# Deferred sub-layer-norm queue of the differential-attention heads and its hand-over to the second output projection

A Trainium2 kernel in Tile, reviewed for correctness before it was run.

## The reference

~~~python
import math
import jax
import jax.numpy as jnp
from jax import lax
import numpy as np
D_MODEL = 1024
BATCH = 1
SEQ = 1024
DEPTH = 2
N_EVEN = (DEPTH + 1) // 2
N_ODD = DEPTH // 2
Q_BLOCK = 128
RMS_EPS = 1e-6
NEG_INF = -1e30
FOX_HEADS = 8
FOX_HEAD_DIM = 64
FOX_WIDTH = FOX_HEADS * FOX_HEAD_DIM
FORGET_BIAS_MEAN = 3.0
MLA_HEADS = 8
MLA_NOPE_DIM = 64
MLA_ROPE_DIM = 32
MLA_V_DIM = 64
MLA_Q_RANK = 384
MLA_KV_RANK = 256
ROPE_THETA = 10000.0
EVEN_IN_WIDTH = 3 * FOX_WIDTH + FOX_HEADS + MLA_Q_RANK + MLA_KV_RANK + MLA_ROPE_DIM
EVEN_MIX_WIDTH = FOX_WIDTH + MLA_HEADS * MLA_V_DIM
DIFF_HEADS = 8
DIFF_HEAD_DIM = 64
DIFF_V_DIM = 2 * DIFF_HEAD_DIM
ODD_IN_WIDTH = 4 * DIFF_HEADS * DIFF_HEAD_DIM + DIFF_HEADS * DIFF_V_DIM
ODD_MIX_WIDTH = DIFF_HEADS * DIFF_V_DIM
D_FF = 2816
CONV_WIDTH = 3
kernel_name = 'hybrid_fox_mla_diffattn_convffn_trunk'
def _rms_norm(x, g):
    xf = x.astype(jnp.float32)
    y = xf * lax.rsqrt(jnp.mean(xf * xf, axis=-1, keepdims=True) + RMS_EPS)
    return (y * g.astype(jnp.float32)).astype(x.dtype)
def _rope_tables(seq, dim, dtype):
    inv = ROPE_THETA ** (-jnp.arange(0, dim, 2, dtype=jnp.float32) / dim)
    ang = jnp.arange(seq, dtype=jnp.float32)[:, None] * inv[None, :]
    return jnp.cos(ang).astype(dtype), jnp.sin(ang).astype(dtype)
def _apply_rope(x, cos, sin):
    x1, x2 = jnp.split(x, 2, axis=-1)
    return jnp.concatenate([x1 * cos - x2 * sin, x1 * sin + x2 * cos], axis=-1)
def _alibi_slopes(n):
    return 2.0 ** (-8.0 * jnp.arange(1, n + 1, dtype=jnp.float32) / n)
def _causal_mask(s0, seq):
    qpos = s0 + jnp.arange(Q_BLOCK)
    kpos = jnp.arange(seq)
    return qpos[:, None] >= kpos[None, :], (qpos[:, None] - kpos[None, :]).astype(jnp.float32)
def _merge_blocks(o):
    o = jnp.moveaxis(o, 0, 1)
    return o.reshape(o.shape[0], -1, o.shape[3] * o.shape[4])
def _fox_attention(q, k, v, log_f):
    seq, dh = q.shape[1], q.shape[3]
    c = jnp.cumsum(log_f, axis=1).transpose(0, 2, 1)
    scale = dh ** -0.5
    def block(i):
        s0 = i * Q_BLOCK
        qb = lax.dynamic_slice_in_dim(q, s0, Q_BLOCK, axis=1)
        cq = lax.dynamic_slice_in_dim(c, s0, Q_BLOCK, axis=2)
        mask, _ = _causal_mask(s0, seq)
        logits = jnp.einsum('bqhd,bkhd->bhqk', qb, k).astype(jnp.float32) * scale
        logits = logits + cq[..., :, None] - c[..., None, :]
        logits = jnp.where(mask, logits, NEG_INF)
        p = jax.nn.softmax(logits, axis=-1).astype(v.dtype)
        return jnp.einsum('bhqk,bkhd->bqhd', p, v)
    return _merge_blocks(lax.map(block, jnp.arange(seq // Q_BLOCK)))
def _mla_attention(q_nope, q_rope, k_nope, k_rope, v):
    seq = q_nope.shape[1]
    scale = (MLA_NOPE_DIM + MLA_ROPE_DIM) ** -0.5
    def block(i):
        s0 = i * Q_BLOCK
        qn = lax.dynamic_slice_in_dim(q_nope, s0, Q_BLOCK, axis=1)
        qr = lax.dynamic_slice_in_dim(q_rope, s0, Q_BLOCK, axis=1)
        mask, _ = _causal_mask(s0, seq)
        logits = (jnp.einsum('bqhd,bkhd->bhqk', qn, k_nope)
                  + jnp.einsum('bqhr,bkr->bhqk', qr, k_rope)).astype(jnp.float32) * scale
        logits = jnp.where(mask, logits, NEG_INF)
        p = jax.nn.softmax(logits, axis=-1).astype(v.dtype)
        return jnp.einsum('bhqk,bkhd->bqhd', p, v)
    return _merge_blocks(lax.map(block, jnp.arange(seq // Q_BLOCK)))
def _diff_attention(q1, q2, k1, k2, v, lam, slopes):
    seq, dh = q1.shape[1], q1.shape[3]
    scale = dh ** -0.5
    def block(i):
        s0 = i * Q_BLOCK
        q1b = lax.dynamic_slice_in_dim(q1, s0, Q_BLOCK, axis=1)
        q2b = lax.dynamic_slice_in_dim(q2, s0, Q_BLOCK, axis=1)
        mask, dist = _causal_mask(s0, seq)
        alibi = -slopes[:, None, None] * dist[None]
        l1 = jnp.einsum('bqhd,bkhd->bhqk', q1b, k1).astype(jnp.float32) * scale + alibi
        l2 = jnp.einsum('bqhd,bkhd->bhqk', q2b, k2).astype(jnp.float32) * scale + alibi
        p = (jax.nn.softmax(jnp.where(mask, l1, NEG_INF), axis=-1)
             - lam * jax.nn.softmax(jnp.where(mask, l2, NEG_INF), axis=-1)).astype(v.dtype)
        return jnp.einsum('bhqk,bkhd->bqhd', p, v)
    return _merge_blocks(lax.map(block, jnp.arange(seq // Q_BLOCK)))
def _even_mixer(h, w_in, b_forget, q_norm, w_uq, kv_norm, w_ukv, w_out, cos, sin):
    bsz, seq, _ = h.shape
    proj = h @ w_in
    cuts = np.cumsum([FOX_WIDTH, FOX_WIDTH, FOX_WIDTH, FOX_HEADS, MLA_Q_RANK, MLA_KV_RANK]).tolist()
    fq, fk, fv, fg, c_q, c_kv, k_r = jnp.split(proj, cuts, axis=-1)
    shp = (bsz, seq, FOX_HEADS, FOX_HEAD_DIM)
    log_f = jax.nn.log_sigmoid((fg + b_forget).astype(jnp.float32))
    fox_out = _fox_attention(fq.reshape(shp), fk.reshape(shp), fv.reshape(shp), log_f)
    q = (_rms_norm(c_q, q_norm) @ w_uq).reshape(bsz, seq, MLA_HEADS, MLA_NOPE_DIM + MLA_ROPE_DIM)
    q_nope, q_rope = jnp.split(q, [MLA_NOPE_DIM], axis=-1)
    q_rope = _apply_rope(q_rope, cos[:, None, :], sin[:, None, :])
    kv = (_rms_norm(c_kv, kv_norm) @ w_ukv).reshape(bsz, seq, MLA_HEADS, MLA_NOPE_DIM + MLA_V_DIM)
    k_nope, v = jnp.split(kv, [MLA_NOPE_DIM], axis=-1)
    k_rope = _apply_rope(k_r, cos, sin)
    mla_out = _mla_attention(q_nope, q_rope, k_nope, k_rope, v)
    return jnp.concatenate([fox_out, mla_out], axis=-1) @ w_out
def _odd_mixer(h, w_in, lq1, lk1, lq2, lk2, subln, w_out, slopes, lambda_init):
    bsz, seq, _ = h.shape
    qk_w = DIFF_HEADS * 2 * DIFF_HEAD_DIM
    q, k, v = jnp.split(h @ w_in, [qk_w, 2 * qk_w], axis=-1)
    q = q.reshape(bsz, seq, DIFF_HEADS, 2, DIFF_HEAD_DIM)
    k = k.reshape(bsz, seq, DIFF_HEADS, 2, DIFF_HEAD_DIM)
    v = v.reshape(bsz, seq, DIFF_HEADS, DIFF_V_DIM)
    f32 = jnp.float32
    lam = (jnp.exp(jnp.sum(lq1.astype(f32) * lk1.astype(f32)))
           - jnp.exp(jnp.sum(lq2.astype(f32) * lk2.astype(f32))) + lambda_init)
    o = _diff_attention(q[..., 0, :], q[..., 1, :], k[..., 0, :], k[..., 1, :], v, lam, slopes)
    o = o.reshape(bsz, seq, DIFF_HEADS, DIFF_V_DIM)
    o = _rms_norm(o, subln) * (1.0 - lambda_init)
    return o.reshape(bsz, seq, ODD_MIX_WIDTH) @ w_out
def _causal_dwconv(a, w, b):
    seq = a.shape[1]
    ap = jnp.pad(a, ((0, 0), (CONV_WIDTH - 1, 0), (0, 0)))
    out = b
    for tap in range(CONV_WIDTH):
        out = out + ap[:, tap:tap + seq] * w[tap]
    return out
def _conv_ffn(h, w_up, conv_w, conv_b, w_down):
    gate, val = jnp.split(h @ w_up, [D_FF], axis=-1)
    act = jax.nn.gelu(_causal_dwconv(gate, conv_w, conv_b), approximate=True)
    return (act * val) @ w_down
def setup_inputs(seed: int = 0) -> dict:
    key = jax.random.key(seed)
    ks = jax.random.split(key, 23)
    f32 = jnp.float32
    def nrm(k, shape, scale):
        return jax.random.normal(k, shape, f32) * scale
    def gain(k, shape):
        return 1.0 + nrm(k, shape, 0.1)
    return {
        'x': nrm(ks[0], (BATCH, SEQ, D_MODEL), 1.0),
        'norm_mix_pre': gain(ks[1], (DEPTH, D_MODEL)),
        'norm_mix_post': gain(ks[2], (DEPTH, D_MODEL)),
        'norm_ffn_pre': gain(ks[3], (DEPTH, D_MODEL)),
        'norm_ffn_post': gain(ks[4], (DEPTH, D_MODEL)),
        'even_w_in': nrm(ks[5], (N_EVEN, D_MODEL, EVEN_IN_WIDTH), D_MODEL ** -0.5),
        'even_b_forget': FORGET_BIAS_MEAN + nrm(ks[6], (N_EVEN, FOX_HEADS), 0.5),
        'even_q_norm': gain(ks[7], (N_EVEN, MLA_Q_RANK)),
        'even_w_uq': nrm(ks[8], (N_EVEN, MLA_Q_RANK, MLA_HEADS * (MLA_NOPE_DIM + MLA_ROPE_DIM)), MLA_Q_RANK ** -0.5),
        'even_kv_norm': gain(ks[9], (N_EVEN, MLA_KV_RANK)),
        'even_w_ukv': nrm(ks[10], (N_EVEN, MLA_KV_RANK, MLA_HEADS * (MLA_NOPE_DIM + MLA_V_DIM)), MLA_KV_RANK ** -0.5),
        'even_w_out': nrm(ks[11], (N_EVEN, EVEN_MIX_WIDTH, D_MODEL), EVEN_MIX_WIDTH ** -0.5),
        'odd_w_in': nrm(ks[12], (N_ODD, D_MODEL, ODD_IN_WIDTH), D_MODEL ** -0.5),
        'odd_lambda_q1': nrm(ks[13], (N_ODD, DIFF_HEAD_DIM), 0.1),
        'odd_lambda_k1': nrm(ks[14], (N_ODD, DIFF_HEAD_DIM), 0.1),
        'odd_lambda_q2': nrm(ks[15], (N_ODD, DIFF_HEAD_DIM), 0.1),
        'odd_lambda_k2': nrm(ks[16], (N_ODD, DIFF_HEAD_DIM), 0.1),
        'odd_subln': gain(ks[17], (N_ODD, DIFF_V_DIM)),
        'odd_w_out': nrm(ks[18], (N_ODD, ODD_MIX_WIDTH, D_MODEL), ODD_MIX_WIDTH ** -0.5),
        'ffn_w_up': nrm(ks[19], (DEPTH, D_MODEL, 2 * D_FF), D_MODEL ** -0.5),
        'ffn_conv_w': nrm(ks[20], (DEPTH, CONV_WIDTH, D_FF), CONV_WIDTH ** -0.5),
        'ffn_conv_b': nrm(ks[21], (DEPTH, D_FF), 0.02),
        'ffn_w_down': nrm(ks[22], (DEPTH, D_FF, D_MODEL), D_FF ** -0.5),
    }
def reference(x, norm_mix_pre, norm_mix_post, norm_ffn_pre, norm_ffn_post,
              even_w_in, even_b_forget, even_q_norm, even_w_uq, even_kv_norm, even_w_ukv, even_w_out,
              odd_w_in, odd_lambda_q1, odd_lambda_k1, odd_lambda_q2, odd_lambda_k2, odd_subln, odd_w_out,
              ffn_w_up, ffn_conv_w, ffn_conv_b, ffn_w_down):
    cos, sin = _rope_tables(x.shape[1], MLA_ROPE_DIM, x.dtype)
    slopes = _alibi_slopes(DIFF_HEADS)
    for layer in range(DEPTH):
        i = layer // 2
        h = _rms_norm(x, norm_mix_pre[layer])
        if layer % 2 == 0:
            m = _even_mixer(h, even_w_in[i], even_b_forget[i], even_q_norm[i], even_w_uq[i],
                            even_kv_norm[i], even_w_ukv[i], even_w_out[i], cos, sin)
        else:
            lambda_init = 0.8 - 0.6 * math.exp(-0.3 * layer)
            m = _odd_mixer(h, odd_w_in[i], odd_lambda_q1[i], odd_lambda_k1[i], odd_lambda_q2[i],
                           odd_lambda_k2[i], odd_subln[i], odd_w_out[i], slopes, lambda_init)
        x = x + _rms_norm(m, norm_mix_post[layer])
        h = _rms_norm(x, norm_ffn_pre[layer])
        f = _conv_ffn(h, ffn_w_up[layer], ffn_conv_w[layer], ffn_conv_b[layer], ffn_w_down[layer])
        x = x + _rms_norm(f, norm_ffn_post[layer])
    return x
_drawn_inputs = setup_inputs
def setup_inputs(seed=0):
    import zlib
    import numpy as np
    out = dict(_drawn_inputs(seed))
    spreads = {}
    factors = {'odd_lambda_k1': 2.951, 'ffn_conv_b': 3.415, 'odd_lambda_k2': 3.269}
    for name, (base, spread) in spreads.items():
        noise = np.random.default_rng([zlib.crc32(name.encode()), seed]).standard_normal(out[name].shape)
        drawn = base * np.exp(spread * noise) if base else spread * noise
        out[name] = jnp.asarray(drawn.astype(out[name].dtype))
    for name, factor in factors.items():
        out[name] = (out[name] * factor).astype(out[name].dtype)
    return out
~~~

## The kernel before

This version produced NaN or inf:

~~~text
NonfiniteError: oT1_101 has 16384 nan elements, 25%
~~~

Parts that the change does not touch are left out, as marked.

~~~python
import math
from contextlib import ExitStack
from itertools import chain
import concourse.bass as bass
import concourse.tile as tile
from concourse import mybir
from concourse.masks import make_identity
from concourse._compat import with_exitstack
F32 = mybir.dt.float32
F32R = mybir.dt.float32r
I32 = mybir.dt.int32
BF16 = mybir.dt.bfloat16
AF = mybir.ActivationFunctionType
ALU = mybir.AluOpType
PSUM = bass.MemoryType.PSUM
DRAM = bass.MemoryType.DRAM
P = 128
S = 1024
D = 1024
KT = 8
FF = 2816
NF = 22
NP = 11
TAIL = 5
FOX_DENSE = (21, 21, 16, 16, 21, 21, 5, 13)
DIFF_DENSE = (29, 31, 28, 32, 30, 30, 28, 25)
GRAIN = 1
LAG = 8
NA = 2
PP = 1
WU = 16
VB = ("mm", "mm", "S", "S") * 2
LV = 1
AH = (1, 1)
VT = "Q"
SB = 4
P2T = "mm"
MLA_DENSE = (8, 8, 6, 6, 6, 7, 18, 18)
HALF = 512
EPS = 1e-6
BIG = 3.0e38
LAMBDA_INIT = 0.8 - 0.6 * math.exp(-0.3)
MLA_SCALE = 96.0 ** -0.5
C_CW = 0
C_CB = 132
C_SUB = 176
C_QN = 177
C_KVN = 180
C_BF = 182
NCOL = 183
# ... lines 51 to 53 left out
def trunk(ctx: ExitStack, tc: tile.TileContext, a: dict):
    nc = tc.nc
    sb = ctx.enter_context(tc.tile_pool(name="sb", bufs=1))
    ps = ctx.enter_context(tc.tile_pool(name="ps", bufs=1, space=PSUM))
    dr = ctx.enter_context(tc.tile_pool(name="dr", bufs=1, space=DRAM))
    BUFS = dict(X=14, Q=18, T=6, raw=2, WL=8)
    SHAPE = dict(X=[P, 4, HALF], Q=[P, HALF], T=[P, 1024], raw=[P, 1024], WL=[P, HALF])
# ... lines 61 to 64 left out
    def buf(tag, name):
        return sb.tile(SHAPE[tag], F32, tag=tag, name=nm(name), bufs=BUFS[tag])
    PB = dict(S=2, mm=2, tr=3, pv=1)
    def bank(tag, n=HALF):
        return ps.tile([P, n], F32, tag=tag, name=nm("ps" + tag), bufs=PB[tag])
    def small(n, tag, bufs=SB):
        return sb.tile([P, n], F32, tag=tag, name=nm(tag), bufs=bufs)
    def ostage(name, n=256, bufs=1):
        return sb.tile([P, n], F32, tag="os" + name, name=nm("os" + name), bufs=bufs)
    ident = sb.tile([P, P], F32, tag="ident", name="ident")
    make_identity(nc, ident)
    ones = sb.tile([P, P], F32, tag="ones", name="ones")
    nc.vector.memset(ones, 1.0)
    epsc = sb.tile([P, 1], F32, tag="eps", name="eps")
    nc.vector.memset(epsc, EPS)
    cols = sb.tile([P, NCOL], F32, tag="cols", name="cols")
    maskd = sb.tile([P, P], F32, tag="maskd", name="maskd")
    warm = sb.tile([P, 1], F32, tag="warm", name="warm")
# ... lines 83 to 86 left out
    xd = [a["x"]] + [dr.tile([S, D], F32, tag=f"xd{i}", name=f"xd{i}") for i in range(3)] + [a["out"]]
    cn_d = dr.tile([5, P, S], F32, tag="cn_d", name="cn_d")
    kr_d = dr.tile([2, 32, S], F32, tag="kr_d", name="kr_d")
    cr_d = dr.tile([2, S], F32, tag="cr_d", name="cr_d")
    ck_d = dr.tile([8, S], F32, tag="ck_d", name="ck_d")
    oT_d = [dr.tile([2, 8, P, S], F32, tag=f"oT{i}", name=f"oT{i}") for i in range(2)]
    u_d = [{n: dr.tile([NP, P, HALF], F32, tag=f"u{n}{i}", name=f"u{n}{i}") for n in ("A11", "A12", "A22", "S1", "S2", "S3", "S4")}
# ... lines 94 to 109 left out
    def mm3(out, prods, first, last):
        n = len(prods)
        for j, (l, r) in enumerate(prods):
# ... lines 113 to 115 left out
            if pace["after"] is not None:
                tc.add_manual_dep(ins, pace["after"].name, behind, reason="pace")
# ... lines 118 to 253 left out
    def scores(prods, i, t, bias, scale=-1.0, diag=None):
        W = (i + 1) * P
# ... lines 256 to 278 left out
    PTQ = {i: sb.tile([P, HALF], F32, tag=f"pt{i}", name=f"pt{i}") for i in range(2)}
# ... lines 280 to 444 left out
    def ffn_up(layer, H):
        prepped = {}
        def prep(f):
# ... lines 448 to 452 left out
            A = {}
# ... lines 454 to 477 left out
        def run_a(f):
            A = prepped[f]
            return prod("S", A["S4"], H["B22"]), prod("tr", A["S3"], H["T3"])
        def run_b(f, p3, p7):
            A = prepped.pop(f)
# ... lines 483 to 539 left out
        for i, f in enumerate(order):
            for g in order[:NA] if i == 0 else order[max(i, NA):i + 1]:
                if g not in pa:
                    pa[g] = run_a(g)
            y[f] = run_b(f, *pa.pop(f))
            if i % 2:
                spill(f - NP, y.pop(f - NP), y.pop(f))
            if i + 2 < NF:
                prep(order[i + 2])
    def ffn_down(layer, fin_e, fin_a, fin_b):
# ... lines 550 to 574 left out
        def prod(an, bn, tags, between=(), tail=0):
# ... lines 576 to 582 left out
            for g0 in range(0, NP, 2):
# ... lines 584 to 600 left out
                if between:
                    between.pop(0)()
            for mt in range(4):
                for g, t in held:
# ... lines 605 to 736 left out
    def fox_head(h, r):
# ... lines 738 to 740 left out
        for j in (3, 2, 1, 0):
            pts = []
            for i in (2 * j, 2 * j + 1):
                W = (i + 1) * P
# ... lines 745 to 795 left out
    def mla_v(g):
        wvm = wload(a["ukv_v"][g], 512)
        if True:
            for half in range(2):
                V = buf("X", "Vm")
# ... lines 801 to 848 left out
    def mla_head(h, r):
        K = 96 if h % 2 == 0 else 128
        done = 0.0
        for j in (3, 2, 1, 0):
            pts = []
            for i in (2 * j, 2 * j + 1):
                W = (i + 1) * P
                t = buf("T", "t")
                qs = slice((i % 4) * P, (i % 4 + 1) * P)
                mn = scores(lambda half, w: hl(tuple(x[:K, qs] for x in r["q"][i // 4]), tuple(x[:K, :w] for x in r["k"][half])),
                            i, t, tmask[:, (7 - i) * P:], -MLA_SCALE)
                li = softmax_exp(t, W, mn)
                nc.gpsimd.tensor_scalar(t[:, :W], t[:, :W], li, 1.0, ALU.mult, ALU.mult)
                pts.append(t)
                done += W / 9216
                yield done
            done = yield from pv64(pts, 2 * j, vblk(vm, h), h % 2, oT_d[0], 4 + h // 2, done)
    part = {}
    dense = chain(named("v1", mla_v(1)), *(named(f"m{p}", mla_qk(p)) for p in range(1, 4)),
                  out_first(a["e_out"], oT_d[0], part))
    ready.add("m0")
    for h in range(8):
        until(dense, f"m{h // 2}", *(["v1"] if h == 4 else []))
        weave(mla_head(h, mqk[h // 2][h % 2]), dense, MLA_DENSE[h])
    def mixer_end(layer, w_src, oT, part, rest=None):
        B, xqs, sse = {}, {}, {}
        gq = buf("X", "gains").rearrange("p (j a) c -> p j (a c)", j=2)
        gpost = gain_bc(a["g_mix_post"][layer], gq[:, 0, :])
        gpre = gain_bc(a["g_ffn_pre"][layer], gq[:, 1, :])
        def fin_0(m):
            xqs[m] = xq_pair("T")
            x_load(m, 2 * layer, xqs[m])
        def fin_e(m, n, src):
            sse[m] = post_early(n, src, gpost, xqs[m][1][:, :HALF])
        def fin_a(m, n, late, early):
            post_late(m, n, late, sse[m], early, gpost, 2 * layer, xqs[m], PP)
            pre_norm_a(xqs[m], gpre)
        def fin_b(m):
            pre_norm_b(xqs.pop(m), ffn_in_evac(B, m))
        up = ffn_up(layer, B)
        out_second(w_src, oT, part, fin_0, fin_e, fin_a, fin_b, lambda n: next(up), rest)
        ffn_in_sums(B)
        run(up)
    def ffn_end(layer, last):
        hT = {}
        gq = buf("X", "gains").rearrange("p (j a) c -> p j (a c)", j=2)
        gpost = gain_bc(a["g_ffn_post"][layer], gq[:, 0, :])
        gpre = None if last else gain_bc(a["g_mix_pre"][layer + 1], gq[:, 1, :])
        xqs, sse = {}, {}
        def fin_e(m, n, src):
            sse[m] = post_early(n, src, gpost, ostage("o", bufs=2).bitcast(BF16))
        def fin_a(m, n, late, early):
            xqs[m] = xq_pair("X")
            x_load(m, 2 * layer + 1, xqs[m])
            post_late(m, n, late, sse[m], early, gpost, 2 * layer + 1, xqs[m], last, last)
            if not last:
                pre_norm_a(xqs[m], gpre)
        def fin_b(m):
            if not last:
                pre_norm_b(xqs.pop(m), hT_evac(hT, m))
        ffn_down(layer, fin_e, fin_a, fin_b)
        return hT
    run(dense)
    mixer_end(0, a["e_out"], oT_d[0], part)
    hT = ffn_end(0, False)
    lv = buf("T", "lv")
    nc.sync.dma_start(lv[:, 0:256], a["lamv"].partition_broadcast(P))
    ls = sb.tile([P, 4], F32, tag="ls", name="ls")
    for j in range(2):
        nc.vector.tensor_tensor(lv[:, 256 + 64 * j:320 + 64 * j], lv[:, 128 * j:128 * j + 64], lv[:, 128 * j + 64:128 * j + 128], ALU.mult)
        nc.vector.tensor_reduce(ls[:, j:j + 1], lv[:, 256 + 64 * j:320 + 64 * j], mybir.AxisListType.X, ALU.add)
    nc.scalar.activation(ls[:, 0:2], ls[:, 0:2], AF.Exp)
    nc.vector.tensor_tensor(ls[:, 2:3], ls[:, 1:2], ls[:, 0:1], ALU.subtract)
    nc.vector.tensor_scalar(ls[:, 2:3], ls[:, 2:3], -LAMBDA_INIT, None, ALU.add)
    nlam = ls[:, 2:3]
    nc.vector.tensor_scalar(ls[:, 3:4], cols[:, C_SUB:C_SUB + 1], 1.0 - LAMBDA_INIT, None, ALU.mult)
    subg = ls[:, 3:4]
    def diff_v(gr, tag="WL"):
        wv = []
        for kp in range(2):
            wv += wload(a["oin_v"][gr, kp], 1024, tag)
        V = dv[gr]
        for half in (0, 1):
            v = V[half] = buf("X", "vd")
            for mp in range(2):
                o = bank("mm")
                for mi in range(2):
                    ms = slice((2 * mp + mi) * P, (2 * mp + mi + 1) * P)
                    for k in range(KT):
                        wk = tuple(t[:, (k % 2) * 256:(k % 2 + 1) * 256] for t in wv[k // 2])
                        mm3(o[:, mi * 256:(mi + 1) * 256], hl(hk(hT, half, k, ms), wk), k == 0, k == KT - 1)
                        if k % (2 * GRAIN) == 2 * GRAIN - 1 and (mi == 0 or k < KT - 1):
                            yield
                ov = o.rearrange("p (m c) -> p m c", m=2)
                hi, lo = v[:, 2 * mp:2 * mp + 2, 0:256], v[:, 2 * mp:2 * mp + 2, 256:512]
                nc.scalar.copy(R(hi), ov)
                nc.vector.tensor_tensor(R(lo), ov, hi, ALU.subtract)
                if mp:
                    ready.add((gr, half))
                yield
    dv = [{} for _ in range(4)]
    dqk = [[] for _ in range(8)]
    diff_qk = lambda h: qk_pair(dqk[h], a["oin_T"][h], a["oin_T"][8 + h], hT, 0.125 * 2.0 ** (h + 1),
                               *([] if h else [(("q", 0), ("k", 0), ("q", 1), ("k", 1))]))
    def sub_a(h, halves, l):
        n = len(halves)
        sc = bank(SUBB, 4 * n)
        for i, half in enumerate(halves):
            for c in range(2):
                sq = ostage("hl"[c])
                nc.scalar.activation(sq, osub[:, half, c * 256:(c + 1) * 256], AF.Square)
                for m in range(2):
                    b = 4 * i + 2 * c + m
                    nc.tensor.matmul(sc[:, b:b + 1], sq[:, m * P:(m + 1) * P], ones[:, 0:1], start=True, stop=True)
        r, rhl = small(8, "r8", 2)[:, :4 * n], small(16, "rhl", 2)
        rh, rl = rhl[:, :4 * n], rhl[:, 8:8 + 4 * n]
        l = l[:, 4 * halves[0]:4 * halves[0] + 4 * n]
        nc.vector.scalar_tensor_tensor(l, l, EPS, l, ALU.mult, ALU.mult)
        rstd_newton(sc, 1.0 / P, r, l)
        nc.vector.tensor_copy(R(rh), r)
        nc.vector.tensor_tensor(rl, r, rh, ALU.subtract)
        return [lambda i=i, half=half: sub_b(h, half, osub[:, half, :], rh[:, 4 * i:4 * i + 4], rl[:, 4 * i:4 * i + 4])
                for i, half in enumerate(halves)]
    def sub_b(h, half, o, rh, rl):
        eng = nc.vector if h == 7 and LV else nc.gpsimd
        for c in range(2):
            dh, dl = ostage("h"), ostage("l")
            for m in range(2):
                ms, mc = slice(m * P, (m + 1) * P), slice(2 * c + m, 2 * c + m + 1)
                eng.tensor_scalar(R(dh[:, ms]), ident, rh[:, mc], 1.0, ALU.mult, ALU.mult)
                eng.tensor_scalar(R(dl[:, ms]), ident, rl[:, mc], 1.0, ALU.mult, ALU.mult)
            rb = bank(SUBB, 256)
            nc.tensor.matmul(rb, ones_r, R(dh), start=True, stop=False)
            nc.tensor.matmul(rb, ones_r, R(dl), start=False, stop=True)
            oc = o[:, c * 256:(c + 1) * 256]
            nc.vector.scalar_tensor_tensor(oc, oc, subg, rb, ALU.mult, ALU.mult)
            oh, ol = ostage("o", bufs=2), ostage("o", bufs=2)
            split(oc, oh, ol, eng)
            qs = slice(half * HALF + c * 256, half * HALF + (c + 1) * 256)
            nc.sync.dma_start(oT_d[1][0, h, :, qs], oh)
            nc.sync.dma_start(oT_d[1][1, h, :, qs], ol)
    def diff_head(h, maps, V, pend):
        hc = (h % 2) * P
        done, l1s = 0.0, small(8, "l1", 2)
        for j in (3, 2, 1, 0):
            i0 = 2 * j
            pts = []
            for i in (i0, i0 + 1):
                W = (i + 1) * P
                lc = l1s[:, i:i + 1]
                es = []
                for r in maps:
                    t = buf("T", "t")
                    mn = scores(lambda half, w: qk2(r, i, half, w), i, t, dist[:, (7 - i) * P:], -(2.0 ** -(h + 1)))
                    rs = softmax_exp(t, W, mn, None if es else lc)
                    es.append(t)
                    done += W / 18432
                    if len(es) < 2:
                        yield done
                f = small(1, "f")
                nc.vector.tensor_scalar(f, rs, lc, nlam, ALU.mult, ALU.mult)
                nc.vector.scalar_tensor_tensor(es[0][:, :W], es[1][:, :W], f, es[0][:, :W], ALU.mult, ALU.add)
                pts.append(es[0])
                yield done
            if pend:
                pend[:0] = pend.pop(0)() or []
            ov = bank("pv", 256)
            nb = i0 + 2
            for kb in range(0, nb, 2):
                for (b, hi, lo, c0) in p_transpose(pts, i0, kb):
                    v = V[b // 4][:, b % 4, :]
                    mm3(ov[:, c0:256], hl((v[:, hc:hc + P], v[:, 256 + hc:256 + hc + P]), (hi, lo)), b == 0, b == nb - 1)
                    done += (256 - c0) / 9216
                if kb + 2 < nb:
                    yield done
            o = osub[:, j // 2, :]
            nc.scalar.copy(o[:, (j % 2) * 256:(j % 2 + 1) * 256], ov)
            if h == 7 and j % 2 == 0:
                pend.append(lambda half=j // 2: sub_a(h, [half], l1s))
            elif j == 0:
                pend.append(lambda: sub_a(h, [0, 1], l1s))
            yield done
    values, maps = diff_v(0, VT), diff_qk(0)
    while (0, 0) not in ready:
        next(values)
    while not dqk[0] or 0 not in dqk[0][0]["k"]:
        next(maps)
    run(values)
    run(maps)
    PTQ["t"] = buf("X", "ptq")
    misc = buf("X", "distq")
    dist = misc[:, 0:2, :].rearrange("p a c -> p (a c)")
    osub = misc[:, 2:4, :]
    nc.sync.dma_start(dist, a["dist"])
    pend = []
    SUBB = "tr"
    part = {}
    dense = chain(*(named(f"d{n}", diff_qk(n)) if n < 8 else named(f"v{n - 8}", diff_v(n - 8)) for n in (1, 9, 2, 3, 10, 4, 5, 11, 6, 7)),
                  out_first(a["o_out"], oT_d[1], part))
    ready.update(("d0", "v0"))
    for h in range(8):
        until(dense, f"d{h}", f"v{h // 2}")
        weave(diff_head(h, dqk[h], dv[h // 2], pend), dense, DIFF_DENSE[h])
    def rest():
        while pend:
            pend[:0] = pend.pop(0)() or []
    run(dense)
    mixer_end(1, a["o_out"], oT_d[1], part, rest)
    ffn_end(1, True)
def _layout(inp):
    import numpy as np
    f = np.float32
    c = np.ascontiguousarray
    def tiles(w, n, width=128):
        k = w.shape[0] // 128
        return c(w.reshape(k, 128, n, width).transpose(2, 1, 0, 3))
    def rows(w, per):
        k = w.shape[0] // 128
        return c(w.reshape(k // per, per, 128, w.shape[1]).transpose(0, 2, 1, 3))
    o = {}
    o["x"] = c(inp["x"].reshape(S, D))
    for name, src in (("g_mix_pre", "norm_mix_pre"), ("g_mix_post", "norm_mix_post"),
                      ("g_ffn_pre", "norm_ffn_pre"), ("g_ffn_post", "norm_ffn_post")):
        o[name] = c(inp[src])
    w = inp["even_w_in"][0]
    o["ein_T"] = tiles(np.concatenate([w[:, :1024], w[:, 1544:2184]], 1), 13).reshape(13, 128, 1024)
    kr = w[:, 2184:2216]
    misc = np.concatenate([kr, kr[:, 16:], kr[:, :16], w[:, 1536:1544]], 1)
    o["ein_misc"] = c(misc.reshape(8, 128, 72).transpose(1, 0, 2)).reshape(128, 576)
    o["ein_v"] = rows(w[:, 1024:1536], 2).reshape(4, 128, 1024)
    uq = inp["even_w_uq"][0].reshape(384, 8, 96)
    uq = np.concatenate([uq[:, :, :64].reshape(384, 512), uq[:, :, 64:80].reshape(384, 128), uq[:, :, 80:].reshape(384, 128)], 1)
    o["uq"] = tiles(uq, 6).reshape(6, 128, 384)
    ukv = inp["even_w_ukv"][0].reshape(256, 8, 128)
    o["ukv_k"] = tiles(c(ukv[:, :, :64]).reshape(256, 512), 4).reshape(4, 128, 256)
    o["ukv_v"] = tiles(c(ukv[:, :, 64:]).reshape(256, 512), 2, 256).reshape(2, 128, 512)
    o["e_out"] = c(inp["even_w_out"][0]).reshape(8, 128, 1024)
    o["o_out"] = c(inp["odd_w_out"][0]).reshape(8, 128, 1024)
    w = inp["odd_w_in"][0]
    o["oin_T"] = tiles(w[:, :2048], 16).reshape(16, 128, 1024)
    v = w[:, 2048:].reshape(2, 4, 128, 4, 256)
    o["oin_v"] = c(v.transpose(3, 0, 2, 1, 4)).reshape(4, 2, 128, 1024)
    up = inp["ffn_w_up"].reshape(2, 8, 128, 2, NF, 128)
    o["ffn_up"] = c(up.transpose(0, 4, 3, 2, 1, 5)).reshape(2, NF, 2, 128, 1024)
    o["ffn_down"] = c(inp["ffn_w_down"].reshape(2, NF, 128, 1024))
    cols = np.zeros((128, NCOL), f)
    cols[:, C_CW:C_CW + 132] = inp["ffn_conv_w"].reshape(2, 3, NF, 128).transpose(3, 0, 1, 2).reshape(128, 132)
    cols[:, C_CB:C_CB + 44] = inp["ffn_conv_b"].reshape(2, NF, 128).transpose(2, 0, 1).reshape(128, 44)
    cols[:, C_SUB] = inp["odd_subln"][0]
    cols[:, C_QN:C_QN + 3] = inp["even_q_norm"][0].reshape(3, 128).T
    cols[:, C_KVN:C_KVN + 2] = inp["even_kv_norm"][0].reshape(2, 128).T
    cols[:8, C_BF] = inp["even_b_forget"][0]
    o["cols"] = cols
    o["lamv"] = c(np.concatenate([inp["odd_lambda_q1"][0], inp["odd_lambda_k1"][0], inp["odd_lambda_q2"][0], inp["odd_lambda_k2"][0]]))
    inv = (f(10000.0) ** (-np.arange(0, 32, 2, dtype=f) / f(32))).astype(f)
    ang = (np.arange(S, dtype=f)[:, None] * inv[None, :]).astype(f)
    cos, sin = np.cos(ang).astype(f).T, np.sin(ang).astype(f).T
    o["rope_q"] = c(np.stack([np.tile(cos, (8, 1)), np.tile(sin, (8, 1))]))
    o["rope_k"] = c(np.concatenate([cos, cos, -sin, sin]))
    p_, j_ = np.arange(128)[:, None], np.arange(1024)[None, :]
    dist = (p_ + 896 - j_).astype(f)
    o["tmask"] = np.where(dist >= 0, f(0), f(-1e30)).astype(f)
    o["maskd"] = c(o["tmask"][:, 896:])
    o["dist"] = np.where(dist >= 0, -dist, f(-1e30)).astype(f)
    return o
def kernel(**inputs):
    import numpy as _np
    import concourse.bacc as _bacc
    import concourse.tile as _tile
    from concourse import mybir as _mybir
    from concourse.bass_utils import run_bass_kernel_spmd as _run
    lay = _layout({k: _np.asarray(v) for k, v in inputs.items()})
    nc = _bacc.Bacc("TRN2", target_bir_lowering=False, num_devices=1)
    arrays, args = {}, {}
    for name, arr in lay.items():
        arrays[f"in_{name}_dram"] = arr
        args[name] = nc.dram_tensor(f"in_{name}_dram", arr.shape, _mybir.dt.from_np(arr.dtype), kind="ExternalInput").ap()
    args["out"] = nc.dram_tensor("out_0_dram", (S, D), _mybir.dt.float32, kind="ExternalOutput").ap()
    with _tile.TileContext(nc, schedule_with_timeline_sim=True, auto_bufs=True) as tc:
        trunk(tc, args)
    r = _run(nc, [arrays], core_ids=[0])
    return r.results[0]["out_0_dram"].reshape(1, S, D)
~~~

## The change

The per-head RMS norm of the differential attention is deferred through the list `pend`. `sub_a` computes the row statistics, `sub_b` applies them and stores one half of the sequence to `oT_d[1]`, and one queued item is issued per query group of the following head. The change issues one more item right after the last head, so that the upper half of head 7 is stored before the second output projection begins to load it. `rest` still drains what remains, which is the lower half of head 7.

~~~diff
--- before.py
+++ after.py
@@ -1048,8 +1048,9 @@
     ready.update(("d0", "v0"))
     for h in range(8):
         until(dense, f"d{h}", f"v{h // 2}")
         weave(diff_head(h, dqk[h], dv[h // 2], pend), dense, DIFF_DENSE[h])
+    pend.pop(0)()
     def rest():
         while pend:
             pend[:0] = pend.pop(0)() or []
     run(dense)
~~~

## The check

The check is the build for the chip, then a run in the instruction-level simulator with its race detector on. The run must end, and the outputs must be finite and agree with the reference within bounds. The ways it can end:

A. it passes
B. a data race: two accesses to the same memory (SBUF, PSUM or DRAM) that nothing orders, a PSUM bank conflict among them
C. a semaphore race: a wait that different increments can meet, or an increment or clear that is not ordered with a wait and can change what the wait sees
D. deadlock or hang: instructions wait on each other for ever, whether the build finds the cycle, the simulator stops, or the run times out
E. NaN or inf turns up in an output or on the way
F. wrong values: finite, but they differ from the reference by more than the check allows
G. a read of memory that was never written or still holds another tile's data, or an access out of bounds
H. the build refuses the kernel: no space, an operand or instruction that the hardware rules do not allow, or a check of the builder such as low-precision accumulation
I. the chip stops the program with an error

## The review, before the run

**The failure before the change.** The failing read of `oT1` has 65536 elements with 25% NaN. That fits a load of four heads by 128 tokens in which one head was never stored.

Trace `pend` through head 7, which is entered with [a6]:
- j=3 runs a6 and leaves [b6 half 0, b6 half 1].
- j=2 runs b6 half 0, then appends a7[1].
- j=1 runs b6 half 1.
- j=0 runs a7[1], which puts b7 half 1 in front, then appends a7[0].

The list after the loop is [b7 half 1, a7[0]].

**The added line.** `pend.pop(0)()` runs b7 half 1. Its return value is None, so no closure is lost. `rest` then runs a7[0] and the b7 half 0 it returns. Every head and half is now stored once. Head 7 queues half 1 first, which suggests that `out_second` loads the upper tokens before calling `rest`. That body is not shown, so some risk of the same NaN remains.

**Lifetime of `osub` (least trusted).** `osub = misc[:, 2:4, :]` is [128, 2, 512], which holds 1024 queries of a single head. There is no second buffer.

Each query group writes `o = osub[:, j // 2, :]` through `nc.scalar.copy(o[:, (j % 2) * 256:(j % 2 + 1) * 256], ov)`. Half 1 is therefore rewritten at j=3 and j=2, and half 0 at j=1 and j=0. The pop `if pend: pend[:0] = pend.pop(0)() or []` runs once per j, before that group's copy.

For head h+1, with [a_h] pending:
- j=3: a_h reads both halves of head h, which is correct. The copy then puts head h+1 into half 1, columns 256:512.
- j=2: b_h half 0 runs. Half 0 still belongs to head h, so this is correct. The copy then puts head h+1 into half 1, columns 0:256.
- j=1: b_h half 1 runs. All of `osub[:, 1, :]` now belongs to head h+1.

So b_h half 1 multiplies head h+1's data by head h's `rb` and `subg`. It stores the result at `oT_d[1][0, h, :, 512:1024]` and the matching low part. Because `oc` is scaled in place, head h+1's own half 1 is also spoiled before a_{h+1} squares it.

This happens for h = 0 to 6. Head 7 half 1 has already been scaled by b6 half 1, so `subg` is applied to it twice. Tokens 512 to 1023 of layer 1 get wrong mixer input in every head.

The scheduler keeps this program order as ordinary dependencies on `misc`, so no race is reported. The numbers are finite, since attention outputs are multiplied by another head's finite factors. The post norm and residual carry an error of order one into `out`, far outside any fp32 bound. Draining all three items before the j=3 copy would avoid it. The added line does not touch this order.

**Checked and found safe.**
- `l1` has two slots. Head h's tile is last read by a_h at j=3 of head h+1, or at `rest` for head 7.
- `r8` and `rhl` have two slots. b_h half 1 uses `rhl` at j=1, before the second following `sub_a`.
- The column sums in `sc` are independent single matmuls with `start=True` in one bank. The Trainium skill's page "PSUM — Partial Sum Buffer" says such a start clears the written bits and not the data, so neighbouring columns survive.
- The GpSimd operands in `sub_b` (`ident`, `rh`, `rl`, `dh`, `dl`, `oc`, `oh`, `ol`) are in SBUF. The PSUM tile `rb` is read by `nc.vector`.
- The extra pop takes a `tr` bank and `osh`/`osl`/`oso` slots as the pops inside the heads do, and it adds no new holding pattern.
- The `oT_d[1]` stores and later loads are tracked through the DRAM tile.
- The lambdas capture each generator's own `h`, and `half` and `i` are bound as defaults.

Chances: A 5%, B 1%, C 0%, D 2%, E 8%, F 82%, G 1%, H 1%, I 0%.

Forecast: F.

## The result

The version gave wrong values.

~~~text
output 0 (1, 1024, 1024): relative error 5.286e-01 (under 2e-2 is asked for); farthest at (0, 682, 324): -0.2340390682220459 for 8.560905456542969
~~~

## The repair

A later version passed the same check. Against the failing version:

~~~diff
--- before.py
+++ after.py
@@ -962,19 +962,19 @@
                     nc.tensor.matmul(sc[:, b:b + 1], sq[:, m * P:(m + 1) * P], ones[:, 0:1], start=True, stop=True)
         r, rhl = small(8, "r8", 2)[:, :4 * n], small(16, "rhl", 2)
         rh, rl = rhl[:, :4 * n], rhl[:, 8:8 + 4 * n]
         l = l[:, 4 * halves[0]:4 * halves[0] + 4 * n]
         nc.vector.scalar_tensor_tensor(l, l, EPS, l, ALU.mult, ALU.mult)
         rstd_newton(sc, 1.0 / P, r, l)
         nc.vector.tensor_copy(R(rh), r)
         nc.vector.tensor_tensor(rl, r, rh, ALU.subtract)
         return [lambda i=i, half=half: sub_b(h, half, osub[:, half, :], rh[:, 4 * i:4 * i + 4], rl[:, 4 * i:4 * i + 4])
-                for i, half in enumerate(halves)]
+                for i, half in reversed(list(enumerate(halves)))]
     def sub_b(h, half, o, rh, rl):
         eng = nc.vector if h == 7 and LV else nc.gpsimd
         for c in range(2):
             dh, dl = ostage("h"), ostage("l")
             for m in range(2):
                 ms, mc = slice(m * P, (m + 1) * P), slice(2 * c + m, 2 * c + m + 1)
                 eng.tensor_scalar(R(dh[:, ms]), ident, rh[:, mc], 1.0, ALU.mult, ALU.mult)
                 eng.tensor_scalar(R(dl[:, ms]), ident, rl[:, mc], 1.0, ALU.mult, ALU.mult)
             rb = bank(SUBB, 256)
@@ -1009,18 +1009,20 @@
                 nc.vector.tensor_scalar(f, rs, lc, nlam, ALU.mult, ALU.mult)
                 nc.vector.scalar_tensor_tensor(es[0][:, :W], es[1][:, :W], f, es[0][:, :W], ALU.mult, ALU.add)
                 pts.append(es[0])
                 yield done
             if pend:
                 pend[:0] = pend.pop(0)() or []
             ov = bank("pv", 256)
             nb = i0 + 2
             for kb in range(0, nb, 2):
+                if j == 3 and kb == 4 and pend:
+                    pend.pop(0)()
                 for (b, hi, lo, c0) in p_transpose(pts, i0, kb):
                     v = V[b // 4][:, b % 4, :]
                     mm3(ov[:, c0:256], hl((v[:, hc:hc + P], v[:, 256 + hc:256 + hc + P]), (hi, lo)), b == 0, b == nb - 1)
                     done += (256 - c0) / 9216
                 if kb + 2 < nb:
                     yield done
             o = osub[:, j // 2, :]
             nc.scalar.copy(o[:, (j % 2) * 256:(j % 2 + 1) * 256], ov)
             if h == 7 and j % 2 == 0:
@@ -1043,19 +1045,18 @@
     pend = []
     SUBB = "tr"
     part = {}
     dense = chain(*(named(f"d{n}", diff_qk(n)) if n < 8 else named(f"v{n - 8}", diff_v(n - 8)) for n in (1, 9, 2, 3, 10, 4, 5, 11, 6, 7)),
                   out_first(a["o_out"], oT_d[1], part))
     ready.update(("d0", "v0"))
     for h in range(8):
         until(dense, f"d{h}", f"v{h // 2}")
         weave(diff_head(h, dqk[h], dv[h // 2], pend), dense, DIFF_DENSE[h])
-    pend.pop(0)()
     def rest():
         while pend:
             pend[:0] = pend.pop(0)() or []
     run(dense)
     mixer_end(1, a["o_out"], oT_d[1], part, rest)
     ffn_end(1, True)
 def _layout(inp):
     import numpy as np
     f = np.float32
~~~

## Which parts matter

Each of these was run through the same check:

- only the part of the repair at lines 971 to 971 (from `for i, half in enumerate(halves)]`) of the failing version: gave wrong values ("output 0 (1, 1024, 1024): relative error 3.769e-01 (under 2e-2 is asked for); farthest at (0, 807, 193): 1.234092354774475 for -7.179845809936523")
- only the part of the repair at lines 1018 to 1018 (from `for (b, hi, lo, c0) in p_transpose(pts, i0, kb):`) of the failing version: produced NaN or inf ("NonfiniteError: oT1_101 has 16384 nan elements, 25%")
- only the part of the repair at lines 1052 to 1052 (from `pend.pop(0)()`) of the failing version: produced NaN or inf ("NonfiniteError: oT1_101 has 16384 nan elements, 25%")
- the repair without its part at lines 971 to 971 (from `for i, half in enumerate(halves)]`) of the failing version: gave wrong values ("output 0 (1, 1024, 1024): relative error 3.769e-01 (under 2e-2 is asked for); farthest at (0, 807, 193): 1.234092354774475 for -7.179845809936523")
- the repair without its part at lines 1018 to 1018 (from `for (b, hi, lo, c0) in p_transpose(pts, i0, kb):`) of the failing version: produced NaN or inf ("NonfiniteError: oT1_101 has 16384 nan elements, 25%")
- the repair without its part at lines 1052 to 1052 (from `pend.pop(0)()`) of the failing version: produced NaN or inf ("NonfiniteError: oT1_101 has 16384 nan elements, 25%")

## Why

**The fault.** `osub = misc[:, 2:4, :]` holds one head's attention output, two halves of 512 queries, with no second buffer. `sub_a` and `sub_b` of head h run from `pend` while head h+1 writes the same bytes. Each query group pops at most one item with `pend[:0] = pend.pop(0)() or []`, and after its matmuls it writes 256 columns with `nc.scalar.copy(o[:, (j % 2) * 256:(j % 2 + 1) * 256], ov)`. In the failing version `sub_a` returns half 0 first (`for i, half in enumerate(halves)]`).

Take head h+1 entered with [a_h], for h = 0 to 6:
- j=3: a_h runs and leaves [b_h half 0, b_h half 1]. The copy then replaces half 1, columns 256:512.
- j=2: b_h half 0 runs correctly. The copy then replaces half 1, columns 0:256.
- j=1: b_h half 1 runs, but all of half 1 now belongs to head h+1.

So `sub_b` scales head h+1's data by head h's factors. It stores the result as head h's queries 512 to 1023, and leaves head h+1's half 1 spoiled in place. Dependencies on `misc` keep this program order, so no race was reported, and the values stay finite because another head's factors are finite. The tool's farthest element, token 682, lies in that range.

**The added line.** `pend.pop(0)()` stored head 7's upper half and so removed the earlier NaN. It did not create the overwriting. It let the run get far enough for the overwriting to show in the output.

**The repair.** All three parts are needed in this combination, as the runs show.
- Line 971, `reversed(list(enumerate(halves)))`, puts b_h half 1 first.
- Line 1018 adds a pop at `j == 3 and kb == 4`. There `nb` is 8, so kb takes 0, 2, 4, 6 and the pop comes before the j=3 copy. With the reversal, b_h half 1 runs while half 1 is still whole. b_h half 0 follows at j=2, and half 0 is first written at j=1.
- Line 1052 removes the added pop. The extra pop moves head 7's queue one step on: a7[1] runs at j=1, b7 half 1 at j=0, and only a7[0] is left. The added line would run a7[0] and discard the `[b7 half 0]` it returns. `rest` keeps that list.

The part runs fit:
- Line 971 alone runs b_h half 1 at j=2, after only columns 256:512 were replaced. That spoils tokens 768 to 1023.
- The repair without line 971 runs b_h half 0 at kb=4 and b_h half 1 at j=2. That spoils the same tokens.
- Both report 3.769e-01 with the same farthest element, token 807. The ratio 5.286/3.769 is about 1.40, near √2, as half the wrong tokens would give if the measure is a root of summed squares. The message does not define it.
- With line 1018 and the added pop both present, head 7's lower half is never stored, and the result is NaN.
- With neither present, head 7's upper half waits for `rest`, and the result is the original NaN.

These edits cure the fault, because each half is scaled before its bytes are replaced and each half is stored in time. None of the three is unrelated.

**Not settled.** The body of `out_second` is left out. That it reads the upper tokens before calling `rest` is inferred from the NaN runs. Which read each NaN message names is not settled either.

## On a chip

The chip should give wrong values in the same tokens. By the code, the scaling of head h's half 1 is issued after head h+1 has overwritten it, and dependency tracking on the tile preserves exactly that order. No chip run is shown.

## The review in hindsight

The forecast was right, and so was its cause. What decided it was setting the pop order against the copy order per query group: "b_h half 1 runs. All of `osub[:, 1, :]` now belongs to head h+1." The range it named, tokens 512 to 1023, contains the reported token 682. Its trace of head 7 also explained why the added line removed the NaN.

One gap is the suggested remedy, "Draining all three items before the j=3 copy would avoid it." It would avoid the overwriting, though two suffice, a_h and then b_h half 1, because half 0 is safe until j=1.

More important, draining earlier changes what is left after head 7. The list would then hold only a7[0], and the added `pend.pop(0)()` would throw away its returned closure. That exact form was not run, but the repair without its part at line 1052 leaves the same list and gave NaN. Tracing head 7 again under the proposed order would have shown that the added line must go with it.

## What to carry to other kernels

When work on a shared buffer is deferred through a queue, write down for each trip which item runs and which bytes have already been replaced by the next producer. Each item must run before its own bytes are overwritten, not merely run at some point. After changing how fast a queue drains, trace what is left at its end, because a bare `pop(0)()` there can discard follow-up work that the item returns. A change that removes a NaN may only let an older ordering fault reach the output.
